# A change to a kernel

A Trainium2 kernel in Tile. Each change is traced through the code before it is run; then its result is given, and at the end why.

## The inputs

From the reference program:

~~~python
D_MODEL = 2048
BATCH = 1
SEQ = 256
DEPTH = 2
GRID_W = 64
CTX_LEN = 256
D_MIX = D_MODEL
SGU_WIDTH = D_MIX // 2
SGU_GROUPS = 8
SGU_GROUP_DIM = SGU_WIDTH // SGU_GROUPS
CHUNK = 128
ATTN_WIDTH = D_MIX - SGU_WIDTH
HEAD_DIM = 128
N_Q_HEADS = ATTN_WIDTH // HEAD_DIM
N_KV_HEADS = 2
KV_WIDTH = N_KV_HEADS * HEAD_DIM
Q_BLOCK = 128
ROPE_THETA = 10000.0
EPS = 1e-6
SPLIT_POINTS = (
    SGU_WIDTH,
    2 * SGU_WIDTH,
    3 * SGU_WIDTH,
    3 * SGU_WIDTH + ATTN_WIDTH,
    3 * SGU_WIDTH + ATTN_WIDTH + KV_WIDTH,
    3 * SGU_WIDTH + ATTN_WIDTH + 2 * KV_WIDTH,
)
KV_START = SPLIT_POINTS[3]
KV_END = SPLIT_POINTS[5]
D_IN = SPLIT_POINTS[5] + ATTN_WIDTH
kernel_name = "hybrid_sgu_gqa_prefix_dit_block"
_drawn_inputs = setup_inputs
def setup_inputs(seed: int = 0) -> dict:
    key = jax.random.key(seed)
    ks = jax.random.split(key, 16)
    f32 = jnp.float32
    nrm = lambda k, shape: jax.random.normal(k, shape, f32)
    return {
        "x": nrm(ks[0], (BATCH, SEQ, D_MODEL)),
        "c": nrm(ks[1], (BATCH, D_MODEL)),
        "ctx": nrm(ks[2], (BATCH, CTX_LEN, D_MODEL)),
        "c_ctx": nrm(ks[3], (D_MODEL,)),
        "norm_w": 1.0 + 0.02 * nrm(ks[4], (DEPTH, D_MODEL)),
        "w_mod": 0.5 * D_MODEL ** -0.5 * nrm(ks[5], (DEPTH, D_MODEL, 3 * D_MODEL)),
        "b_mod": 0.01 * nrm(ks[6], (DEPTH, 3 * D_MODEL)),
        "w_in": D_MODEL ** -0.5 * nrm(ks[7], (DEPTH, D_MODEL, D_IN)),
        "w_sgu": CHUNK ** -0.5 * nrm(ks[8], (DEPTH, SGU_GROUPS, CHUNK, CHUNK)),
        "b_sgu": 1.0 + 0.02 * nrm(ks[9], (DEPTH, SGU_GROUPS, CHUNK)),
        "v_norm_w": 1.0 + 0.02 * nrm(ks[10], (DEPTH, SGU_GROUPS, SGU_GROUP_DIM)),
        "q_norm_w": 1.0 + 0.02 * nrm(ks[11], (DEPTH, HEAD_DIM)),
        "k_norm_w": 1.0 + 0.02 * nrm(ks[12], (DEPTH, HEAD_DIM)),
        "w_out": D_MIX ** -0.5 * nrm(ks[13], (DEPTH, D_MIX, D_MODEL)),
    }
def setup_inputs(seed=0):
    import zlib
    import numpy as np
    out = dict(_drawn_inputs(seed))
    spreads = {}
    factors = {'ctx': 5.516,
     'norm_w': 8.0,
     'b_mod': 6.729,
     'b_sgu': 8.0,
     'v_norm_w': 8.0,
     'q_norm_w': 8.0,
     'k_norm_w': 8.0}
    for name, (base, spread) in spreads.items():
        noise = np.random.default_rng([zlib.crc32(name.encode()), seed]).standard_normal(out[name].shape)
        drawn = base * np.exp(spread * noise) if base else spread * noise
        out[name] = __import__('jax').numpy.asarray(drawn.astype(out[name].dtype))
    for name, factor in factors.items():
        out[name] = (out[name] * factor).astype(out[name].dtype)
    return out
~~~

## The kernel

This version passes the check below.

~~~python
from contextlib import ExitStack
import concourse.bass as bass
import concourse.tile as tile
from concourse import mybir
from concourse._compat import with_exitstack
F32 = mybir.dt.float32
F32R = mybir.dt.float32r
AF = mybir.ActivationFunctionType
ALU = mybir.AluOpType
AX = mybir.AxisListType
PSUM = bass.MemoryType.PSUM
P = 128
D = 2048
KT = D // P
SEQ = 256
CTX = 256
NTOK = SEQ + CTX
D_IN = 5632
EPS = 1e-6
HD = 128
NLAT = SEQ // P
NT = NTOK // P
NHELD = 3
PACES = ((2, 2), (1, 2), (2, 3))
RAWS = {"raww": 4, "rawm": 2}
WAVE = [{2: (0,), 5: (1,), 8: (2,), 11: (3,), 12: (4,)}, {0: (0,), 3: (1,), 5: (2,), 7: (3,), 9: (4,)},
        {0: (0,), 2: (1,), 4: (2,), 6: (3,), 7: (4,)}]
LAT = (0, 1)
CTXT = (2, 3)
@with_exitstack
def mixer_kernel(ctx: ExitStack, tc: tile.TileContext, a, out):
    nc = tc.nc
    V, S, G, T = nc.vector, nc.scalar, nc.gpsimd, nc.tensor
    cp = ctx.enter_context(tc.tile_pool(name="const", bufs=1))
    u8 = ctx.enter_context(tc.tile_pool(name="u8", bufs=13))
    rawp = ctx.enter_context(tc.tile_pool(name="rawp", bufs=1))
    hlp = ctx.enter_context(tc.tile_pool(name="hlp", bufs=3))
    sp = ctx.enter_context(tc.tile_pool(name="small", bufs=2))
    accp = ctx.enter_context(tc.tile_pool(name="accp", bufs=4, space=PSUM))
    modp = ctx.enter_context(tc.tile_pool(name="modp", bufs=1, space=PSUM))
    msp = ctx.enter_context(tc.tile_pool(name="msp", bufs=3, space=PSUM))
    ctx.enter_context(tc.manual_schedule(engines={mybir.EngineType.PE}))
    cnt = [0]
    def nm(s):
        cnt[0] += 1
        return f"{s}_{cnt[0]}"
    def big(shape, dt=F32, s="big"):
        return u8.tile(shape, dt, tag="u8", name=nm(s))
    def ptile(shape, dt, s="pt"):
        return u8.tile(shape, dt, tag="pt", name=nm(s), bufs=2)
    def misc(s="ms"):
        return msp.tile([P, 512], F32, tag="ms", name=nm(s))
    def const(shape, s, dt=F32):
        return cp.tile(shape, dt, tag=s, name=nm(s))
    def small(shape, tag, dt=F32, bufs=None):
        kw = {} if bufs is None else {"bufs": bufs}
        return sp.tile(shape, dt, tag=tag, name=nm(tag), **kw)
    def t2(shape, s, dt=F32):
        return sp.tile(shape, dt, tag="t2", name=nm(s), bufs=5)
    def view(ap, pat, **kw):
        return ap.rearrange(pat, **kw)
    cc = const([P, KT, 2], "cc")
    nc.sync.dma_start(out=cc, in_=a["cc"])
    xT = []
    for g in range(4):
        t_ = big([P, 4, NTOK], s="xT")
        nc.sync.dma_start(out=t_, in_=view(a["xT"][4 * g * P:(4 * g + 4) * P], "(k p) t -> p k t", p=P))
        xT.append(t_)
    ident = const([P, P], "ident")
    G.dma_start(out=ident, in_=a["ident"])
    sel = const([P, 2], "sel")
    G.dma_start(out=sel, in_=a["sel"])
    ones = const([P, P], "ones")
    V.memset(ones, 1.0)
    nhalf = const([P, 16], "nhalf")
    V.memset(nhalf, -0.5)
    sc = view(small([P, 2, 512], "scb", bufs=1), "p s (k c) -> p (s k) c", c=64)[:, :, :32]
    V.memset(sc, 0.0)
    S.activation(sc[:, :, 0:2], cc, AF.Silu)
    def load_bc(dst, row):
        nc.sync.dma_start(out=dst, in_=row.partition_broadcast(P))
    def layer_consts(l):
        L = {"l": l}
        bm = const([P, 3 * KT], f"bm{l}")
        nc.sync.dma_start(out=bm, in_=a["bmt"][l])
        nw = const([P, KT], f"nw{l}")
        nc.sync.dma_start(out=nw, in_=a["nwt"][l])
        b1 = const([P, KT], f"b1{l}")
        V.tensor_scalar(out=b1, in0=bm[:, KT:2 * KT], scalar1=1.0, scalar2=None, op0=ALU.add)
        L["bm"], L["nw"], L["b1"] = bm, nw, b1
        for key in "ABG":
            L[key] = const([P, KT, 2], f"mod{key}{l}")
        return L
    def layer_consts2(l, L):
        vn = const([P, 8], "vn")
        nc.sync.dma_start(out=vn, in_=a["vnt"][l])
        L["vn"] = vn
        cs = t2([P, 2, 2, HD], "cs")
        nc.sync.dma_start(out=cs, in_=a["cossin"])
        for key, wname, scl in (("k", "k_norm_w", None), ("q", "q_norm_w", HD ** -0.5)):
            w = const([P, HD], "w" + key)
            load_bc(w, a[wname][l])
            if scl is not None:
                V.tensor_scalar(out=w, in0=w, scalar1=scl, scalar2=None, op0=ALU.mult)
            C = const([P, NLAT, HD], "C" + key)
            Sn = const([P, NLAT, HD], "S" + key)
            wb = view(w, "p (o d) -> p o d", o=1).broadcast_to([P, NLAT, HD])
            V.tensor_tensor(out=C, in0=cs[:, 0], in1=wb, op=ALU.mult)
            ws4 = view(w, "p (x h d) -> p x h d", x=2, h=2)
            for h in range(2):
                for n in range(NLAT):
                    V.tensor_tensor(
                        out=view(Sn[:, n], "p (x h d) -> p x h d", x=2, h=2)[:, :, h],
                        in0=view(cs[:, 1, n], "p (x h d) -> p x h d", x=2, h=2)[:, :, h],
                        in1=ws4[:, :, 1 - h], op=ALU.mult)
            L["w" + key], L["C" + key], L["S" + key] = w, C, Sn
    def raw2(tag, src):
        r = rawp.tile([P, 2, 512], F32, tag=tag, name=nm(tag), bufs=RAWS[tag])
        nc.sync.dma_start(out=r, in_=view(src, "(k p) n -> p k n", p=P))
        return r
    def raw_piece(W, col0, h):
        return raw2("raww", W[2 * h * P:(2 * h + 2) * P, col0:col0 + 512])
    def split_piece(rs):
        n = rs.shape[1]
        hi = hlp.tile([P, 2, 512], F32R, tag="hi", name=nm("hi"))[:, :n]
        lo = hlp.tile([P, 2, 512], F32R, tag="lo", name=nm("lo"))[:, :n]
        S.copy(hi, rs)
        V.tensor_tensor(out=lo, in0=rs, in1=hi.bitcast(F32), op=ALU.subtract)
        return hi, lo
    def mod_items(L, kt0, n):
        st = {}
        wd = 2 * n * P
        def load(g):
            def f():
                st[g] = [rawp.tile([P, 2, 512], F32, tag="raww", name=nm("raww"), bufs=RAWS["raww"]) for _ in range(2)]
                for h in range(2):
                    k0 = (4 * g + 2 * h) * P
                    for o, c0 in ((0, kt0 * P), (n * P, D + kt0 * P)):
                        nc.sync.dma_start(
                            out=st[g][h][:, :, o:o + n * P],
                            in_=view(a["w_mod0"][k0:k0 + 2 * P, c0:c0 + n * P], "(k p) n -> p k n", p=P))
            return f
        def compute(g):
            def f():
                if g == 0:
                    st["ps"] = modp.tile([P, 512], F32, tag="mod", name=nm("mod"))
                for j in range(4):
                    T.matmul(st["ps"][32 * j:32 * j + 32, :wd], sc[:, 4 * g + j, :], st[g][j // 2][:, j % 2, :wd],
                             start=(g == 0), stop=(g == 3))
                if g == 3:
                    st["part"] = t2([P, 512], "part")[:, :wd]
                    V.tensor_copy(st["part"], st["ps"][:, :wd])
            return f
        def finish():
            p2 = view(misc("ab")[:, 0:8], "p (j c) -> p j c", c=2)
            for j in range(2 * n):
                T.matmul(p2[:, j, :], st["part"][:, j * P:(j + 1) * P], sel, start=True, stop=True)
            mod_ab(L, p2[:, :n], p2[:, n:2 * n], kt0, n)
        return [load(g) for g in range(4)], [compute(g) for g in range(4)], finish
    def bc_s(t_, o, n, ns):
        return view(t_[:, o:o + n], "p (j o) -> p j o", o=1).broadcast_to([P, n, ns])
    def mod_ab(L, shift, scale, kt0, n):
        ks = slice(kt0, kt0 + n)
        V.tensor_tensor(out=L["B"][:, ks], in0=shift, in1=bc_s(L["bm"], kt0, n, 2), op=ALU.add)
        V.tensor_tensor(out=L["A"][:, ks], in0=scale, in1=bc_s(L["b1"], kt0, n, 2), op=ALU.add)
        V.tensor_tensor(out=L["A"][:, ks], in0=L["A"][:, ks], in1=bc_s(L["nw"], kt0, n, 2), op=ALU.mult)
    def mod_task(row0, ng, ns, pace, finish):
        part = small([P, 32, 2, 4], "mpart", bufs=1)
        junk = modp.tile([P, 512], F32, tag="mod", name=nm("junk"))
        seq = [(q, g) for q in range(4) for g in range(ng)]
        def load(q, g):
            r0 = row0 + 256 * g
            return raw2("rawm", a["w_modt"][r0:r0 + 256, 512 * q:512 * q + 512])
        rs = []
        for i, (q, g) in enumerate(seq):
            for j in range(len(rs), min(i + RAWS["rawm"], len(seq))):
                rs.append(load(*seq[j]))
            if g == 0:
                scb = small([P, 2, 512], "scb", bufs=1)
                G.dma_start(out=view(scb, "p s k -> p (s k)"), in_=a["ccr"][q].partition_broadcast(P))
                S.activation(scb, scb, AF.Silu)
                yield 4
            for b_ in range(2):
                yield pace[b_]
                for s_ in range(ns):
                    V.scalar_tensor_tensor(
                        out=junk, in0=rs[i][:, b_, :], scalar=1.0, in1=scb[:, s_, :], op0=ALU.mult, op1=ALU.mult,
                        accum_out=part[:, 2 * g + b_, s_, q:q + 1])
        tot = small([P, 32, 2], "mtot", bufs=1)[:, :2 * ng, :ns]
        V.tensor_reduce(out=tot, in_=part[:, :2 * ng, :ns, :], axis=AX.X, op=ALU.add)
        finish(tot)
    def mod_gate(L, ns):
        return lambda tot: V.tensor_tensor(out=L["G"][:, :, 0:ns], in0=tot, in1=bc_s(L["bm"], 2 * KT, KT, ns),
                                           op=ALU.add)
    def mod_rest(paces):
        yield from mod_task(0, 8, 2, paces[0], mod_gate(L0, 2))
        yield from mod_task(D, 16, 2, paces[1], lambda tot: mod_ab(L1, tot[:, :KT], tot[:, KT:], 0, KT))
        yield from mod_task(3 * D, 8, 1, paces[2], mod_gate(L1, 1))
    tasks = []
    def spawn(gen, wait=0):
        tasks.append([gen, wait])
    def tick():
        for t in list(tasks):
            if t[1] > 0:
                t[1] -= 1
                continue
            try:
                t[1] = (next(t[0]) or 1) - 1
            except StopIteration:
                tasks.remove(t)
    def three(ps, lh, rh, first, last):
        (lhi, llo), (rhi, rlo) = lh, rh
        T.matmul(ps, lhi, rhi, start=first, stop=False)
        T.matmul(ps, lhi, rlo, start=False, stop=False)
        T.matmul(ps, llo, rhi, start=False, stop=last)
    class Job:
        def __init__(self, W, col0, kind, n, operand, evac, order=(0, 1, 2, 3), pre=None, post=None):
            self.W, self.col0, self.kind, self.n = W, col0, kind, n
            self.operand, self.evac, self.order = operand, evac, order
            self.pre, self.post = pre, post
            self.ps = {}
        def units(self, i, pc):
            kt0 = 4 * self.order[i // 2] + 2 * (i % 2)
            first, last = i == 0, i == 7
            if self.kind == "tok":
                for tt in self.n:
                    if first:
                        self.ps[tt] = accp.tile([P, 512], F32, tag="acc", name=nm("acc"))
                    for k in range(2):
                        three(self.ps[tt], self.operand(kt0 + k, tt), (pc[0][:, k, :], pc[1][:, k, :]),
                              first and k == 0, last and k == 1)
                    if last:
                        self.evac(tt, self.ps[tt])
                    yield
                return
            for fb in range(4):
                if first:
                    self.ps[fb] = accp.tile([P, 512], F32, tag="acc", name=nm("acc"))
                ps = self.ps[fb][:, :self.n]
                fs = slice(fb * P, (fb + 1) * P)
                for k in range(2):
                    three(ps, (pc[0][:, k, fs], pc[1][:, k, fs]), self.operand(kt0 + k),
                          first and k == 0, last and k == 1)
                if last:
                    self.evac(fb, ps)
                if self.n == NTOK or fb % 2:
                    yield
    LOOK = 2
    class Stream:
        def __init__(self, jobs):
            self.jobs = jobs
            self.seq = [(j, i) for j in jobs for i in range(8)]
            self.raw, self.pcs, self.nr, self.ns = {}, {}, 0, 0
        def ahead(self, n):
            while self.ns < min(n + LOOK + 1, len(self.seq)):
                while self.nr < min(self.ns + RAWS["raww"], len(self.seq)):
                    j, i = self.seq[self.nr]
                    self.raw[self.nr] = raw_piece(j.W, j.col0, 2 * j.order[i // 2] + i % 2)
                    self.nr += 1
                self.pcs[self.ns] = split_piece(self.raw[self.ns])
                self.ns += 1
        def run(self, first, last):
            for n in range(first, last):
                self.ahead(n)
                j, i = self.seq[n]
                if i == 0 and j.pre:
                    j.pre()
                for _ in j.units(i, self.pcs[n]):
                    tick()
                if i == 7 and j.post:
                    j.post()
    def rstd_of(ss, n, mean_n):
        r = small([P, 16], "rs", bufs=12)[:, :n]
        V.tensor_scalar(out=r, in0=ss, scalar1=1.0 / mean_n, scalar2=EPS, op0=ALU.mult, op1=ALU.add)
        G.tensor_tensor(out=r, in0=r, in1=nhalf[:, :n], op=ALU.pow)
        return r
    def bc_last(ap, n, w):
        return view(ap, "p (h o) -> p h o", o=1).broadcast_to([P, n, w])
    def head_norm(q, n):
        sq = t2([P, 512], "sq")[:, :n * HD]
        S.activation(view(sq, "p (h d) -> p h d", h=n), q, AF.Square)
        ss = small([P, 16], "ss", bufs=12)[:, :n]
        V.tensor_reduce(out=ss, in_=view(sq, "p (h d) -> p h d", h=n), axis=AX.X, op=ALU.add)
        r = rstd_of(ss, n, HD)
        V.tensor_tensor(out=q, in0=q, in1=bc_last(r, n, HD), op=ALU.mult)
    def norm_rope(L, key, q, n, tt):
        head_norm(q, n)
        if tt >= NLAT:
            wb = view(L["w" + key], "p (o d) -> p o d", o=1).broadcast_to([P, n, HD])
            V.tensor_tensor(out=q, in0=q, in1=wb, op=ALU.mult)
            return
        C = view(L["C" + key][:, tt], "p (o d) -> p o d", o=1).broadcast_to([P, n, HD])
        tm = t2([P, 512], "sq")[:, :n * HD]
        t2v = view(tm, "p (h x e d) -> p h x e d", h=n, x=2, e=2)
        qv = view(q, "p h (x e d) -> p h x e d", x=2, e=2)
        Sv = view(L["S" + key][:, tt], "p (o x e d) -> p o x e d", o=1, x=2, e=2)
        for e in range(2):
            V.tensor_tensor(out=t2v[:, :, :, e], in0=qv[:, :, :, 1 - e],
                            in1=Sv[:, :, :, e].broadcast_to([P, n, 2, 32]), op=ALU.mult)
        V.tensor_tensor(out=q, in0=q, in1=C, op=ALU.mult)
        V.tensor_tensor(out=q, in0=q, in1=view(tm, "p (h d) -> p h d", h=n), op=ALU.add)
    def evac_split(hi, lo, ps):
        S.copy(hi, ps)
        V.tensor_tensor(out=lo, in0=ps, in1=hi.bitcast(F32), op=ALU.subtract)
    def attention_task(L, kv, qa, units, done, pace):
        kT = big([P, 2, 2, NTOK], F32R, s="kT")
        kh = [view(kv[:, tt, 0:256], "p (h d) -> p h d", h=2) for tt in range(NT)]
        for tt in range(NT):
            norm_rope(L, "k", kh[tt], 2, tt)
            yield 2
        vs = big([P, 2, NT, 256], F32R, s="vs")
        for tt in range(NT):
            ps = misc("kt")
            for h in range(2):
                T.transpose(out=ps[:, h * P:(h + 1) * P], in_=kh[tt][:, h, :], identity=ident)
            ts = slice(tt * P, (tt + 1) * P)
            evac_split(kT[:, 0, :, ts], kT[:, 1, :, ts], view(ps[:, :256], "p (h d) -> p h d", h=2))
            evac_split(vs[:, 0, tt], vs[:, 1, tt], kv[:, tt, 256:])
            if tt == 0:
                norm_rope(L, "q", qa[units[0][0]][:, units[0][1]], 4, units[0][1])
            yield 1
        pairs = [(hf, tt, pr) for hf, tt in units for pr in range(2)]
        def queries(hf, tt, pr):
            ps = misc("qt")
            for i in range(2):
                T.transpose(out=ps[:, i * P:(i + 1) * P], in_=qa[hf][:, tt, 2 * pr + i, :], identity=ident)
            qT = [small([P, 2, P], f"qT{i}", F32R) for i in range(2)]
            evac_split(qT[0], qT[1], view(ps[:, :256], "p (h d) -> p h d", h=2))
            return qT
        def keys(tt):
            k0 = 0 if tt < NLAT else SEQ
            return k0, NTOK - k0, (NTOK - k0) // P
        def scores(hf, tt, qT, i):
            k0, nk, _ = keys(tt)
            s_ = misc("s")[:, :nk]
            three(s_, (qT[0][:, i], qT[1][:, i]), (kT[:, 0, hf, k0:], kT[:, 1, hf, k0:]), True, True)
            nmx = small([P, 1], "nmx", bufs=4)
            V.tensor_reduce(out=nmx, in_=s_, axis=AX.X, op=ALU.max, negate=True)
            p_ = small([P, 512], "p")[:, :nk]
            sm = small([P, 1], "sm", bufs=4)
            S.activation(p_, s_, AF.Exp, bias=nmx, accum_out=sm)
            V.reciprocal(sm, sm)
            V.tensor_scalar(out=p_, in0=p_, scalar1=sm, scalar2=None, op0=ALU.mult)
            return p_
        def turn(tt, p_, pt, i):
            _, nk, nkt = keys(tt)
            tp = misc("tp")
            for c in range(nkt):
                T.transpose(out=tp[:, c * P:(c + 1) * P], in_=p_[:, c * P:(c + 1) * P], identity=ident)
            evac_split(pt[:, 0, :nkt, i, :], pt[:, 1, :nkt, i, :], view(tp[:, :nk], "p (c q) -> p c q", c=nkt))
        def values(hf, tt, pr, pt):
            k0, _, nkt = keys(tt)
            o = misc("o")
            vc = slice(hf * HD, (hf + 1) * HD)
            for c in range(nkt):
                kt_ = k0 // P + c
                three(o[:, :256], (vs[:, 0, kt_, vc], vs[:, 1, kt_, vc]),
                      (view(pt[:, 0, c], "p h q -> p (h q)"), view(pt[:, 1, c], "p h q -> p (h q)")),
                      c == 0, c == nkt - 1)
            S.copy(qa[hf][:, tt, 2 * pr:2 * pr + 2, :], view(o[:, :256], "p (h q) -> p h q", h=2))
        yield 1
        qT = queries(*pairs[0])
        yield 2
        prev = None
        for n, (hf, tt, pr) in enumerate(pairs):
            pt = ptile([P, 2, 4, 2, P], F32R)
            p0 = scores(hf, tt, qT, 0)
            if pr == 0 and n + 2 < len(pairs):
                nh, nt_, _ = pairs[n + 2]
                norm_rope(L, "q", qa[nh][:, nt_], 4, nt_)
            yield pace[0]
            if prev:
                turn(*prev[1])
            yield pace[1]
            p1 = scores(hf, tt, qT, 1)
            if n + 1 < len(pairs):
                qT = queries(*pairs[n + 1])
            yield pace[2]
            turn(tt, p0, pt, 0)
            if prev:
                values(*prev[0])
            yield pace[3]
            prev = ((hf, tt, pr, pt), (tt, p1, pt, 1))
        yield 1
        turn(*prev[1])
        yield 2
        values(*prev[0])
        done.append(True)
    def gate_evac(func, buf, ntok):
        def f(fb, ps):
            t_ = t2([P, 512], "act")[:, :ntok]
            S.activation(t_, ps, func)
            b = buf[:, :, fb, :]
            V.tensor_tensor(out=b, in0=b, in1=view(t_, "p (n q) -> p n q", q=P), op=ALU.mult)
        return f
    def to_mix(buf, ntok, mk=big):
        hi = mk([P, 4, ntok], F32R, s="mh")
        lo = mk([P, 4, ntok], F32R, s="ml")
        for fb in range(4):
            b = buf[:, :, fb, :]
            h_ = view(hi[:, fb], "p (n q) -> p n q", q=P)
            S.copy(h_, b)
            V.tensor_tensor(out=view(lo[:, fb], "p (n q) -> p n q", q=P), in0=b, in1=h_.bitcast(F32),
                            op=ALU.subtract)
        return hi, lo
    def sgu_v(L, buf, hf, nt):
        def f(tt, ps):
            b = buf[:, tt]
            S.activation(b, view(ps, "p (g d) -> p g d", g=4), AF.Gelu_apprx_tanh)
            head_norm(b, 4)
        return f
    def sgu_consts(l, hf):
        ws = const([P, 4, P], "ws")
        G.dma_start(out=ws, in_=a["wst"][l][:, 4 * hf:4 * hf + 4, :])
        bs = const([P, 4, P], "bs")
        load_bc(view(bs, "p g t -> p (g t)"), view(a["b_sgu"][l, 4 * hf:4 * hf + 4], "g t -> (g t)"))
        return ws, bs
    def sgu_task(L, buf, hf, nt):
        ws, bs = sgu_consts(L["l"], hf)
        yield 5
        for g in range(4):
            gg = 4 * hf + g
            ps = misc("sg")[:, :nt * P]
            for tt in range(nt):
                T.matmul(ps[:, tt * P:(tt + 1) * P], buf[:, tt, g, :], ws[:, g, :], start=True, stop=True)
            V.scalar_tensor_tensor(
                out=buf[:, :, g, :], in0=view(ps, "p (n q) -> p n q", q=P), scalar=L["vn"][:, gg:gg + 1],
                in1=view(bs[:, g, :], "p (o q) -> p o q", o=1).broadcast_to([P, nt, P]),
                op0=ALU.mult, op1=ALU.add)
            yield 1
    def rows_diag(p1, nt):
        r = rstd_of(p1[:, :nt], nt, D)
        dg = t2([P, 512], "dg")
        for t in range(nt):
            V.tensor_scalar(out=dg[:, t * P:(t + 1) * P], in0=ident, scalar1=r[:, t:t + 1], scalar2=None,
                            op0=ALU.mult)
        return dg
    def rows_bc(dg, nt):
        pb = misc("rsb")
        for t in range(nt):
            ts = slice(t * P, (t + 1) * P)
            T.matmul(pb[:, ts], ones, dg[:, ts], start=True, stop=True)
        return pb[:, :nt * P]
    def rstd_rows(sums, n):
        nt = n // P
        p1 = misc("rs1")
        for t in range(nt):
            T.matmul(p1[:, t:t + 1], sums[:, t * P:(t + 1) * P], ones[:, 0:1], start=True, stop=True)
        return rows_bc(rows_diag(p1, nt), nt)
    def add_square(acc, xs, first):
        if first:
            S.activation(acc, xs, AF.Square)
            return
        q_ = t2([P, 512], "q2")[:, :xs.shape[-1]]
        S.activation(q_, xs, AF.Square)
        V.tensor_tensor(out=acc, in0=acc, in1=q_, op=ALU.add)
    def modulate(L, kt, stream, xs, rb, hi, lo):
        sl = slice(stream, stream + 1)
        t_ = t2([P, 512], "hm")[:, :xs.shape[-1]]
        V.scalar_tensor_tensor(out=t_, in0=xs, scalar=L["A"][:, kt, sl], in1=rb, op0=ALU.mult, op1=ALU.mult)
        S.activation(hi, t_, AF.Identity, bias=L["B"][:, kt, sl])
        V.scalar_tensor_tensor(out=lo, in0=t_, scalar=L["B"][:, kt, sl], in1=hi.bitcast(F32),
                               op0=ALU.add, op1=ALU.subtract)
    U0, VS0, ZA0, Q0, KV0, ZB0 = 0, 1024, 2048, 3072, 4096, 4608
    LATS, CTXS = slice(0, SEQ), slice(SEQ, NTOK)
    L0 = layer_consts(0)
    GROUPS = [(0,), (1,)] + [(k, k + 1) for k in range(2, KT, 2)]
    mods = [mod_items(L0, g[0], len(g)) for g in GROUPS]
    for g in range(3):
        mods[0][0][g]()
    sums0 = t2([P, 512], "sums")
    for kt in range(KT):
        add_square(sums0, xT[kt // 4][:, kt % 4, :], kt == 0)
    rb0 = t2([P, 512], "rb")
    S.copy(rb0, rstd_rows(sums0, NTOK))
    for g in range(4):
        if g == 3:
            mods[0][0][g]()
        mods[0][1][g]()
    mods[0][2]()
    H = [None] * KT
    kv0 = big([P, NT, 512], s="kv")
    qa0 = [big([P, NT, 4, P], s="qa") for _ in range(2)]
    dst0 = [(KV0, kv0)] + [(Q0 + 512 * i, view(qa0[i], "p n h d -> p n (h d)")) for i in range(2)]
    hg = None
    for gi, grp in enumerate(GROUPS):
        n = len(grp)
        for kt in grp:
            if kt % 4 == 0:
                hg = (big([P, 4, NTOK], F32R, s="hh"), big([P, 4, NTOK], F32R, s="hl"))
            H[kt] = (hg[0][:, kt % 4, :], hg[1][:, kt % 4, :])
            for s, ts in ((0, LATS), (1, CTXS)):
                modulate(L0, kt, s, xT[kt // 4][:, kt % 4, ts], rb0[:, ts], H[kt][0][:, ts], H[kt][1][:, ts])
        pcs = []
        r = big([P, 4, 512], s="raw")
        for ci, (c0, _) in enumerate(dst0):
            if ci == 2:
                r = rawp.tile([P, 2, 512], F32, tag="rawm", name=nm("rawm"), bufs=RAWS["rawm"])
            rs = r[:, 2 * (ci % 2):2 * (ci % 2) + n, :]
            nc.sync.dma_start(
                out=rs, in_=view(a["w_in"][0, grp[0] * P:(grp[0] + n) * P, c0:c0 + 512], "(k p) n -> p k n", p=P))
            pcs.append(split_piece(rs))
        nxt = mods[gi + 1] if gi + 1 < len(GROUPS) else None
        if nxt:
            for f in nxt[0]:
                f()
        sched = WAVE[min(gi, len(WAVE) - 1)]
        for u in range(3 * NT + 1):
            if nxt:
                for f in sched.get(u, ()):
                    (nxt[2] if f == 4 else nxt[1][f])()
            if u == 3 * NT:
                break
            ci, tt = divmod(u, NT)
            dst = dst0[ci][1]
            ps = accp.tile([P, 512], F32, tag="acc", name=nm("acc"))
            ts = slice(tt * P, (tt + 1) * P)
            for kk, kt in enumerate(grp):
                three(ps, (H[kt][0][:, ts], H[kt][1][:, ts]), (pcs[ci][0][:, kk, :], pcs[ci][1][:, kk, :]),
                      kk == 0, kk == n - 1)
            if gi == 0:
                S.copy(dst[:, tt], ps)
            else:
                V.tensor_tensor(out=dst[:, tt], in0=ps, in1=dst[:, tt], op=ALU.add)
        if gi == 2:
            layer_consts2(0, L0)
            L1 = layer_consts(1)
    def rhs0(kt):
        return H[kt]
    def lhs0(kt, tt):
        ts = slice(tt * P, (tt + 1) * P)
        return H[kt][0][:, ts], H[kt][1][:, ts]
    w0 = a["w_in"][0]
    S2, MIX, done0 = [None, None], {}, []
    spawn(attention_task(L0, kv0, qa0, [(hf, tt) for hf in range(2) for tt in range(NT)], done0, (1, 1, 1, 2)))
    spawn(mod_rest(PACES))
    def sgu_job0(hf):
        def pre():
            S2[hf] = big([P, NT, 4, P], s="s2")
        def post():
            spawn(sgu_task(L0, S2[hf], hf, NT))
        return Job(w0, VS0 + 512 * hf, "tok", range(NT), lhs0,
                   lambda tt, ps: sgu_v(L0, S2[hf], hf, NT)(tt, ps), pre=pre, post=post)
    def gate_job0(col0, func, buf, post=None):
        return Job(w0, col0, "feat", NTOK, rhs0, lambda fb, ps: gate_evac(func, buf(), NTOK)(fb, ps), post=post)
    def mix_post(g, buf, mk=big):
        def f():
            assert done0
            MIX[g] = to_mix(buf(), NTOK, mk)
        return f
    def mix0(kt):
        return MIX[kt // 4][0][:, kt % 4, :], MIX[kt // 4][1][:, kt % 4, :]
    x1 = [[None, None], [None, None]]
    sums1 = []
    def load_x1():
        MIX[1] = to_mix(S2[1], NTOK)
        sums1.append(view(t2([P, 512], "sums1"), "p (s t) -> p s t", s=2))
        for s, ts in ((0, LATS), (1, CTXS)):
            for i in range(2):
                x1[s][i] = big([P, 8, SEQ], s="x1")
                G.dma_start(out=x1[s][i], in_=view(a["xT"][8 * i * P:(8 * i + 8) * P, ts], "(k p) t -> p k t", p=P))
    def resid(L, kt, s, ps):
        xs = x1[s][kt // 8][:, kt % 8, :]
        V.scalar_tensor_tensor(out=xs, in0=ps, scalar=L["G"][:, kt, s:s + 1], in1=xs, op0=ALU.mult, op1=ALU.add)
        return xs
    def resid_sq(kt, s, ps):
        add_square(sums1[0][:, s], resid(L0, kt, s, ps), kt == 0)
    def out_job0(cn):
        def ev(fb, ps):
            for s, ts in ((0, LATS), (1, CTXS)):
                resid_sq(4 * cn + fb, s, ps[:, ts])
        return Job(a["w_out"][0], 512 * cn, "feat", NTOK, mix0, ev, order=(2, 3, 0, 1),
                   post=(lambda: layer_consts2(1, L1)) if cn == 0 else None)
    GELU, SILU = AF.Gelu_apprx_tanh, AF.Silu
    jobs = [
        sgu_job0(0),
        gate_job0(U0, GELU, lambda: S2[0]),
        gate_job0(ZA0, SILU, lambda: S2[0]),
        gate_job0(ZB0, SILU, lambda: qa0[0], mix_post(2, lambda: qa0[0], ptile)),
        gate_job0(ZB0 + 512, SILU, lambda: qa0[1], mix_post(3, lambda: qa0[1])),
        sgu_job0(1),
        gate_job0(U0 + 512, GELU, lambda: S2[1], mix_post(0, lambda: S2[0])),
        gate_job0(ZA0 + 512, SILU, lambda: S2[1], load_x1),
        out_job0(0), out_job0(1), out_job0(2), out_job0(3),
    ]
    w1 = a["w_in"][1]
    h1 = [None, None]
    qkv1 = {}
    def rhs1(kt):
        return h1[0][kt // 8][:, kt % 8, :], h1[0][2 + kt // 8][:, kt % 8, :]
    def lhs1(kt, tt):
        hh = h1[tt // NLAT]
        ts = slice((tt % NLAT) * P, (tt % NLAT + 1) * P)
        return hh[kt // 8][:, kt % 8, ts], hh[2 + kt // 8][:, kt % 8, ts]
    def q_job1(hf):
        def pre():
            if hf == 0:
                qkv1["q"] = big([P, 2, NLAT, 4, P], s="qa")
        def ev(tt, ps):
            S.copy(view(qkv1["q"][:, hf, tt], "p h d -> p (h d)"), ps)
        return Job(w1, Q0 + 512 * hf, "tok", LAT, lhs1, ev, pre=pre)
    done1, S3, MX = [], [], {}
    def kv_pre1():
        qkv1["kv"] = big([P, NT, 512], s="kv")
    def kv_post1():
        q = qkv1["q"]
        spawn(attention_task(L1, qkv1["kv"], [q[:, 0], q[:, 1]], [(hf, tt) for hf in range(2) for tt in LAT], done1, (2, 1, 2, 3)))
    def sgu_job1(hf):
        def pre():
            if hf == 0:
                S3.append(big([P, 2, NLAT, 4, P], s="s2"))
        def post():
            spawn(sgu_task(L1, S3[0][:, hf], hf, NLAT))
        return Job(w1, VS0 + 512 * hf, "tok", LAT, lhs1,
                   lambda tt, ps: sgu_v(L1, S3[0][:, hf], hf, NLAT)(tt, ps), pre=pre, post=post)
    def gate_job1(col0, func, buf, g=None):
        def post():
            if g is None:
                return
            assert g < 2 or done1
            MX[g] = to_mix(buf(), SEQ)
        return Job(w1, col0, "feat", SEQ, rhs1, lambda fb, ps: gate_evac(func, buf(), SEQ)(fb, ps), post=post)
    def mix1(kt):
        return MX[kt // 4][0][:, kt % 4, :], MX[kt // 4][1][:, kt % 4, :]
    def out_job1(cn):
        def ev(fb, ps):
            kt = 4 * cn + fb
            nc.sync.dma_start(out=out[kt * P:(kt + 1) * P, :], in_=resid(L1, kt, 0, ps))
        return Job(a["w_out"][1], 512 * cn, "feat", SEQ, mix1, ev)
    jobs += [q_job1(0), q_job1(1), Job(w1, KV0, "tok", range(NT), lhs1,
                                      lambda tt, ps: S.copy(qkv1["kv"][:, tt], ps), pre=kv_pre1, post=kv_post1)]
    for hf in range(2):
        jobs += [sgu_job1(hf), gate_job1(U0 + 512 * hf, GELU, lambda hf=hf: S3[0][:, hf]),
                 gate_job1(ZA0 + 512 * hf, SILU, lambda hf=hf: S3[0][:, hf], hf)]
    jobs += [gate_job1(ZB0 + 512 * hf, SILU, lambda hf=hf: qkv1["q"][:, hf], 2 + hf) for hf in range(2)]
    jobs += [out_job1(cn) for cn in range(4)]
    st = Stream(jobs)
    n3 = 8 * 11
    st.run(0, n3)
    pl = [[accp.tile([P, 512], F32, tag="acc", name=nm("acc")) for _ in range(2)] for _ in range(2)]
    def last_unit(n, s, ts):
        _, i = st.seq[n]
        kt0 = 4 * (2, 3, 0, 1)[i // 2] + 2 * (i % 2)
        pc = st.pcs[n]
        for fb in range(4):
            o_ = pl[s][fb // 2][:, (fb % 2) * SEQ:(fb % 2 + 1) * SEQ]
            fs = slice(fb * P, (fb + 1) * P)
            for k in range(2):
                m = mix0(kt0 + k)
                three(o_, (pc[0][:, k, fs], pc[1][:, k, fs]), (m[0][:, ts], m[1][:, ts]),
                      i == 0 and k == 0 and fb % 2 == 0, i == 7 and k == 1 and fb % 2 == 1)
            if fb % 2:
                tick()
    def next_task(s):
        if s:
            yield 8
        for fb in range(4):
            resid_sq(12 + fb, s, pl[s][fb // 2][:, (fb % 2) * SEQ:(fb % 2 + 1) * SEQ])
        yield 6 if s else 2
        p1 = misc("rs1")
        for t in range(NLAT):
            T.matmul(p1[:, t:t + 1], sums1[0][:, s, t * P:(t + 1) * P], ones[:, 0:1], start=True, stop=True)
        dg = rows_diag(p1, NLAT)
        yield 2
        rb = t2([P, 512], "rb1")[:, :SEQ]
        S.copy(rb, rows_bc(dg, NLAT))
        hs = [None] * 4
        h1[s] = hs
        for kt in range(KT):
            if kt % 8 == 0:
                hs[kt // 8] = big([P, 8, SEQ], F32R, s="h1")
                hs[2 + kt // 8] = big([P, 8, SEQ], F32R, s="h1")
            modulate(L1, kt, s, x1[s][kt // 8][:, kt % 8, :], rb, hs[kt // 8][:, kt % 8, :],
                     hs[2 + kt // 8][:, kt % 8, :])
            if kt > 1:
                yield 1
    both = ((0, LATS), (1, CTXS))
    for n in range(n3, n3 + 8 - NHELD):
        st.ahead(n)
        for s, ts in both:
            last_unit(n, s, ts)
    for s, ts in both:
        for n in range(n3 + 8 - NHELD, n3 + 8):
            st.ahead(n)
            last_unit(n, s, ts)
        spawn(next_task(s))
    while h1[0] is None:
        tick()
    st.run(n3 + 8, len(st.seq))
    assert not tasks
def _layout(inputs):
    import numpy as np
    f = lambda k: np.ascontiguousarray(inputs[k])
    x, c, ctx, c_ctx = f("x"), f("c"), f("ctx"), f("c_ctx")
    per_part = lambda v, n: np.ascontiguousarray(v.reshape(v.shape[0], n, P).transpose(0, 2, 1))
    ar = {}
    ar["xT"] = np.ascontiguousarray(np.concatenate([x.reshape(SEQ, D), ctx.reshape(CTX, D)], axis=0).T)
    ar["cc"] = np.ascontiguousarray(np.stack([c.reshape(KT, P).T, c_ctx.reshape(KT, P).T], axis=-1))
    ar["w_in"], ar["w_out"] = f("w_in"), f("w_out")
    w_mod = f("w_mod")
    ar["w_mod0"] = np.ascontiguousarray(w_mod[0, :, :2 * D])
    ar["w_modt"] = np.ascontiguousarray(np.concatenate([w_mod[0, :, 2 * D:].T, w_mod[1].T]))
    ar["ccr"] = np.ascontiguousarray(
        np.stack([c.reshape(4, D // 4), c_ctx.reshape(4, D // 4)], axis=1).reshape(4, D // 2))
    b_mod = f("b_mod")
    ar["bmt"] = per_part(b_mod, 3 * KT)
    ar["nwt"] = per_part(f("norm_w"), KT)
    ar["wst"] = np.ascontiguousarray(f("w_sgu").transpose(0, 3, 1, 2))
    ar["b_sgu"] = f("b_sgu")
    ar["vnt"] = np.ascontiguousarray(f("v_norm_w").transpose(0, 2, 1))
    ar["q_norm_w"], ar["k_norm_w"] = f("q_norm_w"), f("k_norm_w")
    ar["ident"] = np.eye(P, dtype=np.float32)
    sel = np.zeros((P, 2), np.float32)
    for j in range(4):
        for s in range(2):
            sel[32 * j + s, s] = 1.0
    ar["sel"] = sel
    half = HD // 4
    inv = np.float32(10000.0) ** (-np.arange(0, HD // 2, 2, dtype=np.float32) / np.float32(HD // 2))
    t = np.arange(SEQ)
    ang_r = (t // 64).astype(np.float32)[:, None] * inv[None, :]
    ang_c = (t % 64).astype(np.float32)[:, None] * inv[None, :]
    ang = np.concatenate([ang_r, ang_r, ang_c, ang_c], axis=-1)
    sign = np.concatenate([-np.ones(half), np.ones(half), -np.ones(half), np.ones(half)]).astype(np.float32)
    cs = np.stack([np.cos(ang), np.sin(ang) * sign]).astype(np.float32)
    ar["cossin"] = np.ascontiguousarray(cs.reshape(2, NLAT, P, HD).transpose(2, 0, 1, 3))
    return ar
def kernel(**inputs):
    import numpy as np
    import concourse.bacc as bacc
    from concourse.bass_utils import run_bass_kernel_spmd
    nc = bacc.Bacc("TRN2", target_bir_lowering=False, num_devices=1)
    arrays, a = {}, {}
    for k, v in _layout(inputs).items():
        arrays["in_" + k] = v
        a[k] = nc.dram_tensor("in_" + k, v.shape, mybir.dt.from_np(v.dtype), kind="ExternalInput").ap()
    out = nc.dram_tensor("out", (D, SEQ), F32, kind="ExternalOutput").ap()
    with tile.TileContext(nc, schedule_with_timeline_sim=True) as tc:
        mixer_kernel(tc, a, out)
    r = run_bass_kernel_spmd(nc, [arrays], core_ids=[0])
    return np.ascontiguousarray(r.results[0]["out"].T).reshape(1, SEQ, D)
~~~

## The check

Each version is built for the chip and then run in the instruction-level simulator with its race detector on. The run must end, and the outputs must be finite and agree with the reference within bounds. A version can fail by a data race, a semaphore race, a deadlock, NaN or inf, wrong values, a read of memory that it has not written, or a refusal by the build. The simulator fills memory that was never written with NaN and refuses most reads of bytes that still belong to an earlier tile. Tile gives a tile its slot at its first write; tiles of one tag take their slots in the order in which the code first writes them, while other ready work may be reordered; a deadlock over slots is found when the kernel is built.

## Change 1, to the kernel above

~~~diff
--- before.py
+++ after.py
@@ -39,7 +39,7 @@
     accp = ctx.enter_context(tc.tile_pool(name="accp", bufs=4, space=PSUM))
     modp = ctx.enter_context(tc.tile_pool(name="modp", bufs=1, space=PSUM))
     msp = ctx.enter_context(tc.tile_pool(name="msp", bufs=3, space=PSUM))
-    ctx.enter_context(tc.manual_schedule(engines={mybir.EngineType.PE}))
+    ctx.enter_context(tc.manual_schedule(engines={mybir.EngineType.PE, mybir.EngineType.SP}))
     cnt = [0]
     def nm(s):
         cnt[0] += 1
@@ -386,23 +386,21 @@
         yield 2
         values(*prev[0])
         done.append(True)
-    def gate_evac(func, buf, ntok):
+    def gate_evac(func, buf, ntok, mix=None):
         def f(fb, ps):
             t_ = t2([P, 512], "act")[:, :ntok]
             S.activation(t_, ps, func)
             b = buf[:, :, fb, :]
             V.tensor_tensor(out=b, in0=b, in1=view(t_, "p (n q) -> p n q", q=P), op=ALU.mult)
+            if mix is not None:
+                to_mix(buf, mix, fb)
         return f
-    def to_mix(buf, ntok, mk=big):
-        hi = mk([P, 4, ntok], F32R, s="mh")
-        lo = mk([P, 4, ntok], F32R, s="ml")
-        for fb in range(4):
-            b = buf[:, :, fb, :]
-            h_ = view(hi[:, fb], "p (n q) -> p n q", q=P)
-            S.copy(h_, b)
-            V.tensor_tensor(out=view(lo[:, fb], "p (n q) -> p n q", q=P), in0=b, in1=h_.bitcast(F32),
-                            op=ALU.subtract)
-        return hi, lo
+    def to_mix(buf, mix, fb):
+        b = buf[:, :, fb, :]
+        h_ = view(mix[0][:, fb], "p (n q) -> p n q", q=P)
+        S.copy(h_, b)
+        V.tensor_tensor(out=view(mix[1][:, fb], "p (n q) -> p n q", q=P), in0=b, in1=h_.bitcast(F32),
+                        op=ALU.subtract)
     def sgu_v(L, buf, hf, nt):
         def f(tt, ps):
             b = buf[:, tt]
@@ -541,19 +539,27 @@
             spawn(sgu_task(L0, S2[hf], hf, NT))
         return Job(w0, VS0 + 512 * hf, "tok", range(NT), lhs0,
                    lambda tt, ps: sgu_v(L0, S2[hf], hf, NT)(tt, ps), pre=pre, post=post)
-    def gate_job0(col0, func, buf, post=None):
-        return Job(w0, col0, "feat", NTOK, rhs0, lambda fb, ps: gate_evac(func, buf(), NTOK)(fb, ps), post=post)
-    def mix_post(g, buf, mk=big):
-        def f():
-            assert done0
-            MIX[g] = to_mix(buf(), NTOK, mk)
-        return f
-    def mix0(kt):
-        return MIX[kt // 4][0][:, kt % 4, :], MIX[kt // 4][1][:, kt % 4, :]
+    def new_mix(g, mk=big):
+        MIX[g] = [mk([P, 4, NTOK], F32R, s=n_) for n_ in ("mh", "ml")]
+    def gate_job0(col0, func, buf, g=None, mk=big, pre=None, post=None):
+        def ev(fb, ps):
+            if g is not None and fb == 0:
+                assert g < 2 or done0
+                new_mix(g, mk)
+            gate_evac(func, buf(), NTOK, None if g is None else MIX[g])(fb, ps)
+        return Job(w0, col0, "feat", NTOK, rhs0, ev, pre=pre, post=post)
+    def mix_task(g, buf, wait):
+        yield wait
+        new_mix(g)
+        for fb in range(4):
+            to_mix(buf, MIX[g], fb)
+            yield 1
+    def mix0(kt, ts=slice(0, NTOK)):
+        hi, lo = MIX[kt // 4]
+        return hi[:, kt % 4, ts], lo[:, kt % 4, ts]
     x1 = [[None, None], [None, None]]
     sums1 = []
     def load_x1():
-        MIX[1] = to_mix(S2[1], NTOK)
         sums1.append(view(t2([P, 512], "sums1"), "p (s t) -> p s t", s=2))
         for s, ts in ((0, LATS), (1, CTXS)):
             for i in range(2):
@@ -576,11 +582,11 @@
         sgu_job0(0),
         gate_job0(U0, GELU, lambda: S2[0]),
         gate_job0(ZA0, SILU, lambda: S2[0]),
-        gate_job0(ZB0, SILU, lambda: qa0[0], mix_post(2, lambda: qa0[0], ptile)),
-        gate_job0(ZB0 + 512, SILU, lambda: qa0[1], mix_post(3, lambda: qa0[1])),
+        gate_job0(ZB0, SILU, lambda: qa0[0], 2, ptile),
+        gate_job0(ZB0 + 512, SILU, lambda: qa0[1], 3),
         sgu_job0(1),
-        gate_job0(U0 + 512, GELU, lambda: S2[1], mix_post(0, lambda: S2[0])),
-        gate_job0(ZA0 + 512, SILU, lambda: S2[1], load_x1),
+        gate_job0(U0 + 512, GELU, lambda: S2[1]),
+        gate_job0(ZA0 + 512, SILU, lambda: S2[1], 1, pre=lambda: spawn(mix_task(0, S2[0], 10)), post=load_x1),
         out_job0(0), out_job0(1), out_job0(2), out_job0(3),
     ]
     w1 = a["w_in"][1]
@@ -614,12 +620,13 @@
         return Job(w1, VS0 + 512 * hf, "tok", LAT, lhs1,
                    lambda tt, ps: sgu_v(L1, S3[0][:, hf], hf, NLAT)(tt, ps), pre=pre, post=post)
     def gate_job1(col0, func, buf, g=None):
-        def post():
-            if g is None:
-                return
-            assert g < 2 or done1
-            MX[g] = to_mix(buf(), SEQ)
-        return Job(w1, col0, "feat", SEQ, rhs1, lambda fb, ps: gate_evac(func, buf(), SEQ)(fb, ps), post=post)
+        def ev(fb, ps):
+            if g is not None and fb == 0:
+                assert g < 2 or done1
+                t_ = big([P, 2, 4, SEQ], F32R, s="mx")
+                MX[g] = (t_[:, 0], t_[:, 1])
+            gate_evac(func, buf(), SEQ, None if g is None else MX[g])(fb, ps)
+        return Job(w1, col0, "feat", SEQ, rhs1, ev)
     def mix1(kt):
         return MX[kt // 4][0][:, kt % 4, :], MX[kt // 4][1][:, kt % 4, :]
     def out_job1(cn):
@@ -646,8 +653,7 @@
             o_ = pl[s][fb // 2][:, (fb % 2) * SEQ:(fb % 2 + 1) * SEQ]
             fs = slice(fb * P, (fb + 1) * P)
             for k in range(2):
-                m = mix0(kt0 + k)
-                three(o_, (pc[0][:, k, fs], pc[1][:, k, fs]), (m[0][:, ts], m[1][:, ts]),
+                three(o_, (pc[0][:, k, fs], pc[1][:, k, fs]), mix0(kt0 + k, ts),
                       i == 0 and k == 0 and fb % 2 == 0, i == 7 and k == 1 and fb % 2 == 1)
             if fb % 2:
                 tick()
~~~

### Trace

1. Hunks in order.
 - `manual_schedule` gains `EngineType.SP`: every `nc.sync.dma_start` is now issued in code order.
 - `gate_evac` takes `mix` and splits block `fb` right after gating it; `to_mix` handles one block and allocates nothing.
 - `new_mix`, `gate_job0(g, mk, pre, post)` and `mix_task` place the allocation of MIX tiles (tags `u8`, `pt`); `mix0` takes `ts`; `load_x1` loses MIX[1].
 - Job list: MIX[2], MIX[3] and MIX[1] are made in evacuations; MIX[0] is made by a task spawned in the `ZA0 + 512` job.
 - `gate_job1`: MX[g] is one `u8` tile `[P, 2, 4, SEQ]` instead of two.
 - `last_unit` passes `mix0(kt0 + k, ts)`.

2. SP in order: can its head wait on something that needs a later SP DMA? First trips: `mods[0][0][0..2]` loads six `raww` tiles into 4 slots. Load 2 waits for `compute(0)` on PE. Before it on PE stand only the `rstd_rows` matmuls, fed by xT, queued earlier on SP. `sel`, `ident` are on the Pool queue. `compute(0)` needs `cc` and load 0, both earlier. No cycle here.

3. Wave loop. SP order per group: `r` pieces, the `rawm` piece, then eight `raww` tiles for the next group. Tiles 5 to 8 wait for compute 0 and 1 of that group. Those stand in this group's unit list at, for gi=0, u=2 and u=5; the units before them need only `r` and `rawm` pieces, which precede on SP. Compute 2 at u=8 needs load 2, released by then. The next group's `r` follows. The middle and last trips have the same shape, and the last group has no `nxt`.

4. Slots for `r` in `u8` (13). kt=4: H 4, xT 3, kv+qa 3, r 1 = 11. kt=12: H 8, xT 1, kv+qa 3, r 1 = 13. The preceding `r` is freed by splits already written. It fits exactly in code order. `cs` (tag `t2`, 5 slots) after gi=2 waits only for tiles whose readers are already written, `part` included, since `finish` precedes.

5. Stream on SP. `ahead` loads up to ns+3 after splitting ns-1, so four `raww` slots suffice in code order. `mod_task` loads item i+1 after item i-1's readers are written: two `rawm` slots suffice.

6. The held section inverts order. In the latent pass at n=94, `ahead` splits piece 96, whose hi/lo slot (3 buffers) belongs to piece 93, still read by the later ctx pass. Raw load 100 then waits for split 96, so SP stalls until ctx unit 93 runs. Does ctx 93 need a later SP DMA? It reads pieces and MIX only; PE before it holds latent units 94 and 95, whose pieces were loaded earlier. Load 101 waits for ctx 94; before that PE meets `next_task(0)`'s `rs1` matmul at its third tick. That reads `sums1`, from `resid_sq`, needing L0's G, whose task ended near tick 144.

 `modulate` of layer 1 needs L1 A and B: task 2 has 64 × 3 + 16 = 208 ticks after 144, so about 353, while n=94 latent lies past tick 370. Its `rawm` loads are therefore ahead of load 100. Task 3 loads stall behind it, but only L1's G uses them. The stall ends.

7. Other SP users: `load_bc` for `bs`, `wk`, `wq` and the plain load of `vn` overwrite constants whose readers are already written (the sgu task of nine or so ticks ends inside the next job). Output DMAs wait on `resid`, already written. The first raw pieces for the following job stand before them. Closed by `LOOK` prefetch in `ahead`.

8. `assert g < 2 or done0` is now tested at the first block of unit 7 of job 3: 96 + 28 = 124 ticks done. Attention needs 8 + 4 + 1 + 2 + 16 × 5 + 1 + 2 = 98 yield ticks, so it finishes at tick 99. Layer 1: sgu/gate jobs give 6 × 16 = 96, plus 14 = 110; attention needs 8+4+1+2+8×8+1+2 = 82, ending at 83. Both asserts hold, and all `values` writes precede the gating.

9. MIX[2] goes in `pt`, two 8 KiB slots, both free after the last `values`. MIX[3] at its first block: H 8, qa0[1], S2[0], plus 2 = 12, as qa0[0] ended with the fourth block of the preceding job. S2[1]: H 8, S2[0], MIX[3] 2, S2[1] = 12.

10. MIX[0]: spawned at `pre`, `yield 10`, so it writes at tick 11 of the `ZA0 + 512` job, in unit 2 (four ticks a unit). H group 0 was last read in unit 1, so two slots return: 12 - 2 + 2 = 12. Is S2[0] final? Its U and ZA gates are jobs 1 and 2. The task ends by about tick 15 of 32, before `out_job0`. MIX[1] at unit 7 block 0: H 2, MIX[3] 2, MIX[0] 2, S2[1] 1, plus 2 = 9. x1: 6 + 4 = 10. No slot cycle appears.

11. Coverage: each `ev` makes MIX[g] at `fb == 0` and all four blocks are split, each after its V multiply. Out jobs read MIX groups 2, 3, 0, 1; all four are written earlier. `buf[:, :, fb, :]` is [P, 4, P] and `mix[0][:, fb]` [P, 512] viewed as [P, 4, P]. For layer 1, [P, 2, P] against 256. Shapes match.

12. Layer 1 slots: h1[0] 4, x1 2, q, kv, kT, vs, S3 make 11 with kv soon gone; MX[0], MX[1] bring 12 at most. A tile of 2 × 4 × 256 × 4 = 8192 B fits the slot. Hi and lo lie in disjoint halves, and the engines (ScalarE copy, VectorE subtract, both SBUF) are as legal as the operands replaced. Both subtract inputs span all 128 partitions, so they start in one quadrant.

13. `mix0(kt)` without `ts` gives the full 512 columns, with it the stream's 256, so `last_unit` reads the same bytes. Layer 0's MIX is untouched in count going into `next_task`, so the h1 slots behave as counted earlier: MIX[3] frees first under order 2, 3, 0, 1. `to_mix` is found when `f` runs, after its definition.

14. Weighing: no fault was followed to a failure. The riskiest place is the in-order SP queue stalling at raw load 100; it closes because ctx unit 93 in `last_unit` reads only pieces and MIX tiles loaded before. The forecast is that it passes.

Verdict before the run: it passes the check (chance of passing: 86 in 100).

### Result

The version passed the check.

## Why change 1 passed

A near version deadlocked:

~~~text
DeadlockException: Deadlock detected!
Tile ws_1672_9111 (needed by I-9112, InstDMACopy from kernel.py::414) is waiting for a slot of tag 'ws' of pool 'const' (bufs=1); all of that tag's slots are held by ws_1463_8016.
Tile scb_1292_7153 (needed by I-7154, InstDMACopy from kernel.py::180) is waiting for a slot of tag 'scb' of pool 'small' (bufs=1); all of that tag's slots are held by scb_1205_6467.
Tile hi_1228_6797 (needed by I-6799, InstTensorCopy from kernel.py::127) is waiting for a slot of tag 'hi' of pool 'hlp' (bufs=3); all of that tag's slots are held by hi_1218_6678, hi_1222_6736, hi_1225_6767.
[cut]
~~~

From that version to this one (the hunks that bear on the fault; 6 others are left out):

~~~diff
--- before.py
+++ after.py
@@ -40,5 +40,5 @@
     modp = ctx.enter_context(tc.tile_pool(name="modp", bufs=1, space=PSUM))
     msp = ctx.enter_context(tc.tile_pool(name="msp", bufs=3, space=PSUM))
-    ctx.enter_context(tc.manual_schedule(engines={mybir.EngineType.PE, mybir.EngineType.SP, mybir.EngineType.Activation, mybir.EngineType.DVE}))
+    ctx.enter_context(tc.manual_schedule(engines={mybir.EngineType.PE, mybir.EngineType.SP}))
     cnt = [0]
     def nm(s):
~~~

The easiest break is the held section. `last_unit` ticks twice, so `next_task(0)`'s third tick falls midway through context unit 94. There PE, in code order, gets the `rs1` matmul, which reads `sums1` from `resid_sq`. Before the last latent unit, `ahead(95)` writes the split of piece 97. Its hi slot (`bufs=3`; 94, 95, 96 hold them) frees only after unit 94's remaining matmuls, which stand behind `rs1`.

The line that keeps it right is `engines={mybir.EngineType.PE, mybir.EngineType.SP}`. Scalar and Vector may run ready work early, so `resid_sq` passes the blocked `S.copy(hi, rs)` and subtract.

The near version also listed `Activation` and `DVE`. There `resid_sq` stays behind split 97, and split 97, `resid_sq`, `rs1` and unit 94 close a cycle. The message's hi_1228_6797 waits on hi_1218_6678, hi_1222_6736 and hi_1225_6767. The id gaps 58, 31, 30 fit one two-stream unit (48 matmuls), then two latent units (24 each), so these are likely pieces 94 to 97. The `ws` and `scb` waits are likely consequences. The rule, that slots go at first write while other ready work may move, comes from the check's description.

The version that passed has the per-block MIX writes, so they alone do not make the fault.

On a chip. No chip run of this version is shown, and a pass in the simulator leaves that open.

The trace in hindsight. Step 6 decided it: it found the held section, the third-tick `rs1` and that load 101 waits for context 94. Its counts hold (144, 208, 352 ticks before the held part). It closed `resid_sq` on "needing L0's G" alone and did not test its place after split 97 on Scalar and Vector, whose freedom saves it. Step 14 accordingly rests on load 100 and unit 93, not load 101 and unit 94.

Step 13 is false in "as counted earlier": no earlier step counts slots in `next_task`. The count is MIX[0] and MIX[1] 4, x1 4, h1[0] 4, which makes at most 12 of 13, since MIX[3]'s last reads are before the held units.

The result settles the SP-order and slot doubts for the checker.

To carry over. When a change fixes more engines to code order, follow each split that waits for a slot to the matmuls that free it, and check whether those matmuls stand behind work needing a later instruction on the same fixed engine.
